# A change to a kernel

A Trainium2 kernel in raw Bass. Each change is traced through the code before it is run; then its result is given, and at the end why.

## The inputs

From the reference program:

~~~python
D_MODEL = 1024
BATCH = 1
SEQ = 256
DEPTH = 2
HEAD_DIM = 64
N_Q_A = 16
N_KV_A = 2
GROUP_A = N_Q_A // N_KV_A
WINDOW = 128
BLOCK = 128
N_H_B = 16
ROT_DIM = HEAD_DIM // 4
ROPE_THETA = 500000.0
D_FF = -(-8 * D_MODEL // (3 * 256)) * 256
N_MIXERS = 2
N_A = (DEPTH + 1) // 2
N_B = DEPTH // 2
QKV_A = (N_Q_A + 2 * N_KV_A) * HEAD_DIM
QKV_B = 3 * N_H_B * HEAD_DIM
EPS = 1e-6
DEPTH_2 = 1
D_MIX = D_MODEL
D_A = D_MIX // 2
D_B = D_MIX - D_A
N_HEADS_A = 8
HEAD_DIM_A = D_A // N_HEADS_A
N_GROUPS_B = 8
GROUP_DIM_B = D_B // N_GROUPS_B
CHUNK = 128
CONV_WIDTH = 31
D_IN = 2 * D_A + 2 * D_B
D_FF_2 = -(-8 * D_MODEL // (3 * 256)) * 256
N_MOD = 6
_drawn_inputs = setup_inputs
def setup_inputs(seed=0):
    out = dict(first_inputs(seed))
    for name, value in second_inputs(seed + 1).items():
        if name != "x":
            out[name + "_2"] = value
    return out
def setup_inputs(seed=0):
    import zlib
    import numpy as np
    out = dict(_drawn_inputs(seed))
    spreads = {}
    factors = {'ada_b': 3.793,
     'norm1_g': 4.121,
     'q_norm_a': 8.0,
     'k_norm_a': 8.0,
     'sinks_a': 6.178,
     'b_in_2': 6.057,
     'a_ln_g_2': 18.811,
     'a_ln_b_2': 43.473,
     'b_conv_b_2': 4.953,
     'b_gn_g_2': 7.866,
     'b_gn_b_2': 40.211,
     'out_norm_a_g_2': 3.547,
     'out_norm_b_g_2': 2.994,
     'a_spatial_b_2': 4.201,
     'norm2_g_2': 4.137,
     'ada_f_b_2': 2.717}
    for name, (base, spread) in spreads.items():
        noise = np.random.default_rng([zlib.crc32(name.encode()), seed]).standard_normal(out[name].shape)
        drawn = base * np.exp(spread * noise) if base else spread * noise
        out[name] = __import__('jax').numpy.asarray(drawn.astype(out[name].dtype))
    for name, factor in factors.items():
        out[name] = (out[name] * factor).astype(out[name].dtype)
    return out
~~~

## The kernel

This version passes the check below. Parts that the changes do not touch are left out, as marked.

~~~python
from contextlib import ExitStack
import numpy as np
import concourse.bass as bass
from concourse import mybir
F32 = mybir.dt.float32
F32R = mybir.dt.float32r
BF16 = mybir.dt.bfloat16
I32 = mybir.dt.int32
ALU = mybir.AluOpType
ACT = mybir.ActivationFunctionType
AX_X = mybir.AxisListType.X
P = 128
D = 1024
T = 256
KT = D // P
HD = 64
# ... lines 17 to 26 left out
ROT = HD // 4
SCALE = HD ** -0.5
# ... lines 29 to 34 left out
    at, out = 0, {}
# ... lines 36 to 46 left out
FOLDED = 10
# ... lines 48 to 59 left out
N_ROWS = sum(n for _, n in ROWS)
ROW_TILES = -(-N_ROWS // P)
ROWS_IN_TILE = [P, COL["gap"] - P, P, N_ROWS - 3 * P]
EARLY_ROWS, LATE_ROWS = (0, 2), (1, 3)
# ... lines 64 to 73 left out
def row_dmas(tiles):
    return sum(2 if name in ("q_norm_a", "k_norm_a") else 1 for name, _, _, tile, _ in row_pieces() if tile in tiles)
# ... lines 76 to 82 left out
C_INVF, C_ROPE, C_KEEP, C_EPS, C_HALFPI, C_ONE = range(6)
def constants():
# ... lines 85 to 89 left out
    half = ROT // 2
# ... lines 91 to 126 left out
def build(nc, a, out):
    ctx = ExitStack()
    with ctx:
# ... lines 130 to 133 left out
        def sem(name):
            return ctx.enter_context(nc.semaphore(name))
# ... lines 136 to 138 left out
        ADA = sb("ADA", [P, 2, 4, 512])
        ACC = sb("ACC", [P, 2, 512])
        X = sb("X", [P, KT, T])
        XH = sb("XH", [P, KT, T], F32R)
        XL = sb("XL", [P, KT, T], F32R)
        TMP = sb("TMP", [P, KT, T])
        CONST = sb("CONST", [P, K_W])
        VC = sb("VC", [P, N_ROWS])
        MOD = sb("MOD", [P, 160])
        COND = sb("COND", [P, 2 * KT])
        PART = sb("PART", [P, 16 * (40 - FOLDED)])
        COEF = sb("COEF", [P, KT])
        STD = sb("STD", [P, 2])
        RSTD = sb("RSTD", [P, 2])
        SQS = sb("SQS", [P, T])
        RB = sb("RB", [P, T])
        XSUM = sb("XSUM", [P, 2])
# ... lines 156 to 160 left out
        with s1:
# ... lines 162 to 164 left out
            POSI = sb("POSI", [P, T], I32, s1)
# ... lines 166 to 172 left out
            QA = sb("QA", [P, 9, T], F32, s1)
# ... lines 174 to 178 left out
            QRS = sb("QRS", [P, 3, 16], F32, s1)
            QN = sb("QN", [P, 4, T], F32, s1)
            QT2 = sb("QT2", [P, 2, T], F32, s1)
            PR = sb("PR", [P, 2, 2, 384], F32, s1)
            PT = sb("PT", [P, 2, 2, 384], F32, s1)
            SM = sb("SM", [P, 2, 6, 4], F32, s1)
            RS_SUM = sb("RS_SUM", [P, 2, 4], F32, s1)
# ... lines 186 to 197 left out
        with s3:
# ... lines 199 to 205 left out
            BSB = sb("BSB", [P, 4, P], F32, s3)
# ... lines 207 to 220 left out
        with s4:
            XO = sb("XO", [P, KT, T], F32, s4)
            OUT = sb("OUT", [P, 2, D], F32, s4)
# ... lines 224 to 226 left out
        EARLY = [ADA[:, :, :, :].rearrange("p h t n -> p (h t) n")] + [
            RAW[:, s0:s0 + 2, :].rearrange("p s (t n) -> p (s t) n", n=512) for s0 in (0, 2)] + [ADA3[:, :, :]]
        M = ps("M", [P, 8, T])
        AUX = ps("AUX", [P, 8, T])
        MB = M[:, :, :].rearrange("p (b h) t -> p b (h t)", h=2)
        AB4 = AUX[:, :, :].rearrange("p (b h) t -> p b (h t)", h=2)
        ADP = AUX[:, 6, 0:16]
        FIRST = [AB4[:, 1, 0:T + 2], AB4[:, 2, 0:T + 2], MB[:, 0, 0:T + 2], MB[:, 1, 0:T + 2]]
        FIRST_BIAS = [AB4[:, 1:3, T], MB[:, 0:2, T]]
        ON_SUMS = [AUX[:, 5, 32:34], AUX[:, 1, 0:2]]
# ... lines 237 to 242 stand in the diff
            return CONST[:, K0["cols"] + i:K0["cols"] + i + 1]
        def vc(name, i, n=1):
            return VC[:, COL[name] + i:COL[name] + i + n]
        def mod(layer, chunk, i, n=1):
            at = layer * 48 + chunk * 8 + i
            return MOD[:, at:at + n]
        IDENT, ROTM, BLK, ONES, TNEG, ONEG = (kc(n) for n in ("ident", "rot", "blk", "ones", "tneg", "oneg"))
        XTOK = TMP[:, :, :].rearrange("p (m a) t -> p m (a t)", m=2)
        landed = [sem(f"landed{i}") for i in range(4)]
        h_ready, l_ready, w_used, bank_done = sem("h_ready"), sem("l_ready"), sem("w_used"), sem("bank_done")
        a_landed = [sem(f"a_landed{i}") for i in range(2)]
        early_landed = [[sem(f"early_landed{i}_{h}") for h in range(2)] for i in range(len(EARLY))]
        a_chain, acc_red, mod_ready, acc_turned, part_ready = (sem(n) for n in ("a_chain", "acc_red", "mod_ready", "acc_turned", "part_ready"))
        x_ready, sq_ready, sq_sum, ssq_ready, std_ready = (sem(n) for n in ("x_ready", "sq_ready", "sq_sum", "ssq_ready", "std_ready"))
        rstd_ready, rstd_spread, coef_ready, t_ready = (sem(n) for n in ("rstd_ready", "rstd_spread", "coef_ready", "t_ready"))
        hh_ready, xin_ready = sem("hh_ready"), sem("xin_ready")
# ... lines 259 to 265 stand in the diff
        masks_ready, ang_v, ang_s, trig_ready, sink_ready, gain_ready = (
            sem(n) for n in ("masks_ready", "ang_v", "ang_s", "trig_ready", "sink_ready", "gain_ready"))
        qa_sq, qa_gain, qa_ssq, qa_std, qa_rs, qa_spread, qa_n, qa_rot, qa_c, qa_t2, qa_q, ks_t, ks_ready, v_turn, v_turned, va_ready = (
            sem(n) for n in ("qa_sq", "qa_gain", "qa_ssq", "qa_std", "qa_rs", "qa_spread", "qa_n", "qa_rot", "qa_c", "qa_t2", "qa_q", "ks_t", "ks_ready", "v_turn", "v_turned", "va_ready"))
        sa_s, sa_m, sa_mr, sa_nm, sa_d, sa_p, sa_e, sa_t, sa_r, sa_pn, sa_tr, sa_ptc, sa_o = (
            sem(n) for n in ("sa_s", "sa_m", "sa_mr", "sa_nm", "sa_d", "sa_p", "sa_e", "sa_t", "sa_r", "sa_pn", "sa_tr", "sa_ptc", "sa_o"))
        qb_ev, sb_z, sb_zp, sb_az, sb_ex, sb_ln, sb_sp, sb_e, sb_a, sb_o = (
            sem(n) for n in ("qb_ev", "sb_z", "sb_zp", "sb_az", "sb_ex", "sb_ln", "sb_sp", "sb_e", "sb_a", "sb_o"))
        mx_in, mx_tril, mx_wt_t, mx_wt, mx_pad, mx_sg, mx_y0, cv_c, dg_ready, dg_used, ug_ready = (
            sem(n) for n in ("mx_in", "mx_tril", "mx_wt_t", "mx_wt", "mx_pad", "mx_sg", "mx_y0", "cv_c", "dg_ready", "dg_used", "ug_ready"))
        cent_ready, gn_copied = sem("cent_ready"), sem("gn_copied")
        v_x, v_g, v_mu, v_c, v_s2, v_sd, v_rs, v_n, v_b = (sem(n) for n in ("v_x", "v_g", "v_mu", "v_c", "v_s2", "v_sd", "v_rs", "v_n", "v_b"))
        gn_c, gn_sq, gn_var, gn_std, gn_rs, gn_spread, gn_n, yb_ready = (
            sem(n) for n in ("gn_c", "gn_sq", "gn_var", "gn_std", "gn_rs", "gn_spread", "gn_n", "yb_ready"))
        sp_done, ya_t, ya_ready = sem("sp_done"), sem("ya_t"), sem("ya_ready")
        on_sq, on_ssq, on_std, on_rs, on_spread, on_t = (sem(n) for n in ("on_sq", "on_ssq", "on_std", "on_rs", "on_spread", "on_t"))
        xo_ready, o_turned, o_copied, o_stored = (sem(n) for n in ("xo_ready", "o_turned", "o_copied", "o_stored"))
# ... lines 283 to 291 left out
        IN_COLS = [3 * DA, 2 * DA, DA, 0]
        def unscaled(n, j):
            return (KT + 1) * (n - 1) + j + 2
        def slot(base, k):
            return (base + k) % 4
# ... lines 297 to 303 stand in the diff
            for name, r, n, tile, at in row_pieces():
                if tile not in tiles:
                    continue
                src = a[name]
                if name in ("q_norm_a", "k_norm_a"):
                    for h in range(2):
                        engine.dma_start(VROWS[at:at + 1, tile, HD * h:HD * h + HD], src).then_inc(loaded, 16)
                    continue
                if name == "ada_f_b" or name == "norm_f_g":
                    view = src.rearrange("(t p) -> t p", p=P)
                elif name == "b_conv_w_2":
                    view = src[0].rearrange("k (j p) -> (k j) p", p=P)
                else:
                    view = src.rearrange("l (t p) -> (l t) p", p=P)
                engine.dma_start(VROWS[at:at + n, tile, :], view[r:r + n, :]).then_inc(loaded, 16)
        block = ctx.enter_context(nc.Block())
        @block.sync
        def _(sp):
            sp.dma_start(CROWS[0:KT, :], a["c"].rearrange("a (t p) -> (a t) p", p=P)).then_inc(crows_in, 16)
            sp.dma_start(CROWS[KT:2 * KT, :], a["c_2"].rearrange("a (t p) -> (a t) p", p=P)).then_inc(crows_in, 16)
            def ada_load(src, col, b, i=0, halves=(0, 1)):
                if not isinstance(col, int):
                    col = sp.snap(col)
                for h in halves:
                    if b == len(EARLY):
                        sp.wait_ge(a_chain, 4 * h + 4)
                    else:
                        sp.wait_ge(a_chain, summed(b - 1, 4 * h + 4) + 8 * i)
                    sp.dma_start(ADA[:, h, :, :], src[:, 4 * h:4 * h + 4, bass.ds(col, 512)]).then_inc(a_landed[h], 16)
            def ada_block(b):
                ada_load(ada_src[b // 12], 512 * (b % 12), b)
# ... lines 335 to 344 stand in the diff
                for q in range(2):
                    sp.dma_start(RAW[:, s, 1024 * q:1024 * q + 1024].rearrange("p (t n) -> p t n", t=2),
                                 src[:, t0 + 2 * q:t0 + 2 * q + 2, col:col + 512]).then_inc(landed[s], 16)
            def load_gate_up(layer, base, k, col, i=0):
# ... lines 349 to 351 left out
                sp.dma_start(view[:, :, 0:256], gate_src[layer][:, t0:t0 + 4, bass.ds(col, 256)]).then_inc(landed[s], 16)
                sp.dma_start(view[:, :, 256:512], up_src[layer][:, t0:t0 + 4, bass.ds(col, 256)]).then_inc(landed[s], 16)
            def load_down(layer, base, k, row, i=0):
# ... lines 355 to 357 left out
                for q in range(2):
                    sp.dma_start(RAW[:, s, 1024 * q:1024 * q + 1024].rearrange("p (t n) -> p t n", t=1),
                                 down_src[layer][:, bass.ds(rows[q], 1), :]).then_inc(landed[s], 16)
            def feed_forward(layer):
                base, (b0, steps) = U0[f"gu{layer}"], GU_BLOCKS[layer]
                def step(i, before, first):
# ... lines 364 to 430 left out
        def _(pool):
            pool.wait_ge(early_landed[3][1], 16)
            pool.dma_start(CTMP[:, :], a["temp"]).then_inc(misc_in, 16)
            for h in range(2):
                pool.dma_start(SINK[:, h, :], a["sinks_a"][0].partition_broadcast(P)).then_inc(misc_in, 16)
            load_rows(pool, LATE_ROWS, late_rows_in)
            def square_sum(n):
                if n >= 2:
                    pool.wait_ge(ssq_ready, n - 1)
                pool.wait_ge(sq_ready, KT * n + 2)
                pool.tensor_tensor(SQS[:, :], TMP[:, 0, :], TMP[:, 1, :], ALU.add).then_inc(sq_sum, 1)
                for j in range(2, 4):
                    pool.wait_ge(sq_ready, KT * n + j + 1)
                    pool.wait_ge(sq_sum, 3 * (n - 1) + j - 1)
                    pool.tensor_tensor(SQS[:, :], SQS[:, :], TMP[:, j, :], ALU.add).then_inc(sq_sum, 1)
# ... lines 446 to 450 left out
            for e in range(2):
                pool.dma_start(BSB[HD * e:HD * e + HD, :, :],
                               a["a_spatial_b_2"][0].rearrange("(j e) t -> e j t", e=2)[e].partition_broadcast(HD)).then_inc(mx_in, 16)
            pool.dma_start(LNG[:, :], a["a_ln_g_2"][0].partition_broadcast(P)).then_inc(mx_in, 16)
            pool.dma_start(LNB[:, :], a["a_ln_b_2"][0].partition_broadcast(P)).then_inc(mx_in, 16)
            pool.dma_start(BV[:, :], a["b_in_2"][0, DA:2 * DA].partition_broadcast(P)).then_inc(mx_in, 16)
            for n in range(5, 7):
                square_sum(n)
# ... lines 459 to 464 stand in the diff
                if base + k >= 4:
                    act.wait_ge(w_used, base + k - 3 + 4 * i)
                act.activation(WH[:, s, :], RAW[:, s, :], ACT.Copy).then_inc(h_ready, 1)
            def wait_tile(stage, group, n, last_unit):
# ... lines 469 to 472 left out
            def norm(n, base=None):
                act.preload_act_table(ACT.Sqrt)
                for j in range(KT):
                    act.wait_ge(x_ready, KT * n + j + 1)
                    if base is not None and j == 0:
                        act.wait_ge(coef_ready, n + 1)
                        shifts = mod(n // 2, 3 * (n % 2), 0, KT).unsqueeze(2).to_broadcast([P, KT, 2])
                        act.activation(UH[:, :, T:T + 2], shifts, ACT.Copy).then_inc(uh_ready, 1)
                    if base is not None:
                        act.activation(UH[:, j, 0:T], X[:, j, :], ACT.Copy, scale=COEF[:, j:j + 1]).then_inc(uh_ready, 1)
                    act.activation(TMP[:, j, :], X[:, j, :], ACT.Square).then_inc(sq_ready, 1)
                if base is not None:
                    high(base, 2)
                act.wait_ge(ssq_ready, n)
                act.activation(STD[:, :], AUX[:, 0, 0:2], ACT.Sqrt, bias=cc(C_EPS)).then_inc(std_ready, 1)
                if base is not None:
# ... lines 489 to 495 stand in the diff
                    else:
                        act.activation(XH[:, j, :], TMP[:, j, :], ACT.Identity, bias=shift).then_inc(hh_ready, 1)
                    if base is not None and j == 3:
                        high(base, 3)
            def feed_forward(layer):
                base, m0, td = U0[f"gu{layer}"], FT * layer, BD[f"gu{layer}"]
                def gates(i, g):
                    for n in range(2):
                        act.wait_ge(bank_done, i * 2 + td + g + 1)
                        act.activation(TMP[:, 2 * g + n, :], M[:, 4 * g + n, :], ACT.Silu).then_inc(silu_ready, 1)
                def product_highs(i, g):
                    for n in range(2):
                        act.wait_ge(midf_ready, i * 4 + m0 + 2 * g + n + 1)
                        act.activation(MHF[:, bass.ds((i * 4 + 2 * g + n) * T, T)], TMP[:, 4 + 2 * g + n, :], ACT.Copy).then_inc(midh_ready, 1)
# ... lines 510 to 512 left out
                act.preload_act_table(ACT.Silu)
# ... lines 514 to 516 left out
                for n in range(2):
                    act.wait_ge(first_scaled, 8 * layer + n + 1)
                    act.activation(TMP[:, n, :], TMP[:, 6 + n, :], ACT.Silu, bias=BI[:, n:n + 1]).then_inc(silu_ready, 1)
# ... lines 520 to 540 left out
                high(base, 1)
                product_highs(4, 1)
                gates(5, 0)
                product_highs(5, 0)
                with act.Fori(0, 2) as i:
# ... lines 546 to 585 stand in the diff
                high(U0["qkv_a"], k)
            def qa_take(i):
                if i == 0:
                    act.wait_ge(w_used, 1)
                else:
# ... lines 591 to 593 left out
                act.activation(QSQ[:, i % 2, :], M[:, QA_PRODUCT[i], :], ACT.Square).then_inc(qa_sq, 1)
# ... lines 595 to 597 left out
                rows = QA[:, 8, :] if i == 0 else QN[:, i % 4, :]
                gain = vc("k_norm_a" if i == 0 else "q_norm_a", 0)
                act.activation(rows, M[:, QA_PRODUCT[i], :], ACT.Copy, scale=gain).then_inc(qa_gain, 1)
            def qa_roots(g):
                n = len(QA_GROUPS[g])
                act.wait_ge(qa_ssq, QA_GROUPS[g][-1] + 1)
                act.activation(QSTD[:, g, 0:4 * n], AUX[:, 2 * (g % 2), 0:4 * n], ACT.Sqrt, bias=cc(C_EPS)).then_inc(qa_std, 1)
            act.wait_ge(gain_ready, 1)
            qa_take(0)
            act.activation(VTURN[:, :], M[:, 1, :], ACT.Copy).then_inc(v_turn, 1)
            qa_roots(0)
            act.wait_ge(v_turned, 1)
            act.activation(VA[:, :, :], M[:, 1, :].rearrange("p (m d) -> p m d", m=2), ACT.Copy).then_inc(va_ready, 1)
            act.wait_ge(rows_turned, 2)
# ... lines 612 to 623 left out
            def sa_exp(b):
# ... lines 625 to 627 left out
                for e in range(2):
                    for blk, lo, hi in ((0, 0, P), (1, P, 3 * P)):
                        root = 4 * (b % 4) + 2 * blk + e
                        act.activation(PR[:, b % 2, e, lo:hi], MB[:, 2 - 2 * (b % 2) + e, lo:hi], ACT.Exp,
                                       scale=QRS[:, 1 + b // 4, root:root + 1],
                                       bias=SM[:, b % 2, 1, 2 * e + blk:2 * e + blk + 1],
                                       accum_out=RS_SUM[:, b % 2, 2 * e + blk:2 * e + blk + 1]).then_inc(sa_p, 1)
                act.wait_ge(sa_d, b + 1)
                act.activation(SM[:, b % 2, 3, :], SM[:, b % 2, 2, :], ACT.Exp).then_inc(sa_e, 1)
            def sa_divide(b):
                act.wait_ge(sa_r, b + 1)
                p = b % 2
                for e in range(2):
                    for blk, lo, hi in ((0, 0, P), (1, P, 3 * P)):
                        act.activation(PR[:, p, e, lo:hi], PR[:, p, e, lo:hi], ACT.Copy,
                                       scale=SM[:, p, 5, 2 * e + blk:2 * e + blk + 1]).then_inc(sa_pn, 1)
# ... lines 644 to 662 left out
            def qb_copy(g):
                if g % 3 < 2:
                    dst, at = (QB, KB)[g % 3], 4 * (g // 3)
                    for n in range(4):
# ... lines 667 to 672 left out
                        act.activation(dst[:, at + n, :], M[:, 4 * (g % 2) + n, :], ACT.Copy,
                                       scale=SCALE if g % 3 == 0 else 1.0).then_inc(qb_ev, 1)
# ... lines 675 to 793 left out
            for j in range(4):
                act.wait_ge(gn_copied, j + 1)
                act.activation(TMP[:, j, :], CV[:, j, :], ACT.Square).then_inc(gn_sq, 1)
            act.wait_ge(gn_var, 1)
            act.activation(GSTD[:, :], AUX[:, 5, 0:16], ACT.Sqrt, bias=cc(C_EPS)).then_inc(gn_std, 1)
            act.preload_act_table(ACT.Silu)
            for j in range(4):
                act.wait_ge(gn_n, j + 1)
                act.activation(SG[:, j, :], CV[:, j, :], ACT.Silu, scale=vc("b_gn_g_2", j), bias=vc("b_gn_b_2", j)).then_inc(yb_ready, 1)
# ... lines 803 to 807 left out
            for q in range(4):
                act.wait_ge(o_turned, q + 1)
                act.activation(OUT[:, q // 2, 512 * (q % 2):512 * (q % 2) + 512], MB[:, q, :], ACT.Copy).then_inc(o_copied, 1)
        @block.vector
        def _(dve):
# ... lines 813 to 817 left out
                dve.tensor_tensor(WL[:, s, :], RAW[:, s, :], WH[:, s, :], ALU.subtract).then_inc(l_ready, 1)
            def ada_sum(b, second, i=0, rows=range(KT)):
                for kt in rows:
                    w = EARLY[b if b < len(EARLY) else 0][:, kt, :]
                    scale = COND[:, KT * second + kt:KT * second + kt + 1]
# ... lines 823 to 838 stand in the diff
                        dve.scalar_tensor_tensor(out=acc, in0=w, scalar=scale, in1=acc,
                                                 op0=ALU.mult, op1=ALU.add).then_inc(a_chain, 1)
                    if kt == KT - 1 and b >= FOLDED:
                        ada_part(b, i)
            def ada_part(b, i):
                turned = ACC[:, 1, :]
                dve.wait_ge(a_chain, summed(b, KT) + 8 * i)
                dve.transpose(turned, ACC[:, 0, :]).then_inc(acc_turned, 1)
# ... lines 847 to 857 stand in the diff
                at = slice(4 * b, 4 * b + 4 * n)
                dve.tensor_tensor(MOD[:, at], ADP[:, 0:4 * n], VC[:, at], ALU.add).then_inc(mod_ready, n)
            def wait_tile(stage, group, n, last_unit):
                if n < 2:
# ... lines 862 to 864 left out
            def add_tile(layer, chunk, j, mods):
                if j == 0:
                    dve.wait_ge(mod_ready, mods)
                dve.scalar_tensor_tensor(out=X[:, j, :], in0=M[:, j, :], scalar=mod(layer, chunk, j), in1=X[:, j, :],
# ... lines 869 to 876 stand in the diff
                dve.scalar_tensor_tensor(out=COEF[:, :], in0=mod(n // 2, 3 * (n % 2) + 1, 0, KT), scalar=1.0,
                                         in1=vc(name, at, KT), op0=ALU.add, op1=ALU.mult).then_inc(coef_ready, 1)
            def shift_low(n):
                shifts = mod(n // 2, 3 * (n % 2), 0, KT).unsqueeze(2).to_broadcast([P, KT, 2])
                dve.wait_ge(uh_ready, unscaled(n, -1))
                dve.tensor_tensor(UL[:, :, T:T + 2], shifts, UH[:, :, T:T + 2], ALU.subtract).then_inc(ul_ready, 1)
            def unscaled_low(n, j):
# ... lines 884 to 887 left out
                dve.scalar_tensor_tensor(out=UL[:, j, 0:T], in0=X[:, j, :], scalar=COEF[:, j:j + 1], in1=UH[:, j, 0:T],
                                         op0=ALU.mult, op1=ALU.subtract).then_inc(ul_ready, 1)
            def scaled(n, j, rows):
                dve.scalar_tensor_tensor(out=TMP[:, j, :], in0=X[:, j, :], scalar=COEF[:, j:j + 1], in1=rows,
                                         op0=ALU.mult, op1=ALU.mult).then_inc(t_ready, 1)
            def scaled_low(n, fill, q):
                dve.wait_ge(hh_ready, KT * fill + q + 1)
                dve.scalar_tensor_tensor(out=XL[:, q, :], in0=TMP[:, q, :], scalar=mod(n // 2, 3 * (n % 2), q),
                                         in1=XH[:, q, :], op0=ALU.add, op1=ALU.subtract).then_inc(xin_ready, 1)
            def root(n):
                dve.wait_ge(std_ready, n + 1)
                dve.reciprocal(RSTD[:, :], STD[:, :]).then_inc(rstd_ready, 1)
            def norm(n):
                coefficients(n)
                root(n)
                dve.wait_ge(coef_ready, n + 1)
                dve.wait_ge(rstd_spread, n + 1)
                for j in range(KT + 2):
                    if j < KT:
                        scaled(n, j, AUX[:, 1, :])
                    if j >= 2 and n < 6:
                        scaled_low(n, 0, j - 2)
            def late_norm(n, base):
                fill = 3 * (n // 2) + 2 * (n % 2)
# ... lines 912 to 914 left out
                for half in range(2):
                    for j in range(4 * half, 4 * half + 6):
                        if j < 4 * half + 4:
                            scaled(n, j, RB[:, :])
                        if j >= 4 * half + 2:
                            scaled_low(n, fill, j - 2)
                    low(base, 2 + half)
            def feed_forward(layer, before):
# ... lines 923 to 925 left out
                def products(i, g):
                    for n in range(2):
# ... lines 928 to 930 left out
                        dve.tensor_tensor(TMP[:, 4 + 2 * g + n, :], TMP[:, 2 * g + n, :], M[:, 4 * g + 2 + n, :],
                                          ALU.mult).then_inc(midf_ready, 1)
# ... lines 933 to 1020 left out
            def add_out(stage, layer, g):
# ... lines 1022 to 1025 left out
                    if g == 1 and n == 1:
                        for j in range(4):
                            unscaled_low(2 * layer + 1, j)
                if g == 1:
                    for j in range(4, 8):
# ... lines 1031 to 1041 stand in the diff
            dve.wait_ge(ang_v, 1)
            dve.tensor_scalar(A0, A3, cc(C_INVF), None, ALU.mult).then_inc(ang_v, 1)
            dve.wait_ge(ang_v, 2)
            dve.tensor_scalar(A1, A0, float(1 / (2 * np.pi)), ROUND, ALU.mult, ALU.add).then_inc(ang_v, 1)
            dve.wait_ge(ang_v, 3)
            dve.tensor_scalar(A2, A1, -ROUND, None, ALU.add).then_inc(ang_v, 1)
            for q, part in enumerate(two_pi_parts()):
                dve.wait_ge(ang_v, 4 + q)
                src, dst = (A0, A1) if q % 2 == 0 else (A1, A0)
                dve.scalar_tensor_tensor(out=dst, in0=A2, scalar=-part, in1=src, op0=ALU.mult, op1=ALU.add).then_inc(ang_v, 1)
            dve.wait_ge(ang_v, 8)
# ... lines 1053 to 1082 stand in the diff
                    first_row(j)
                if j == 4:
# ... lines 1085 to 1090 stand in the diff
            def qa_recip(g):
                n = len(QA_GROUPS[g])
                dve.wait_ge(qa_std, g + 1)
                dve.reciprocal(QRS[:, g, 0:4 * n], QSTD[:, g, 0:4 * n]).then_inc(qa_rs, 1)
            def qa_keys():
                dve.wait_ge(qa_spread, 1)
                dve.tensor_tensor(QN[:, 0, :], QA[:, 8, :], M[:, 2, :], ALU.mult).then_inc(qa_n, 1)
            def qa_rope(i):
# ... lines 1099 to 1102 left out
                dve.tensor_tensor(QA[:, QA_ROWS[i], :], QN[:, i % 4, :], COS[:, :], ALU.mult).then_inc(qa_c, 1)
# ... lines 1104 to 1106 left out
                dve.tensor_tensor(QT2[:, i % 2, :], AUX[:, 4, :], SIN[:, :], ALU.mult).then_inc(qa_t2, 1)
            def qa_add(i):
                dve.wait_ge(qa_t2, i + 1)
                dve.tensor_tensor(QA[:, QA_ROWS[i], :], QA[:, QA_ROWS[i], :], QT2[:, i % 2, :], ALU.add).then_inc(qa_q, 1)
# ... lines 1111 to 1176 left out
            for b in range(8):
# ... lines 1178 to 1185 left out
                half = KT // 2 * (b % 2)
# ... lines 1187 to 1232 left out
            for t in range(8):
# ... lines 1234 to 1244 left out
                if t < 4:
                    half = KT // 2 * (t % 2)
# ... lines 1247 to 1320 left out
            for j in range(4):
                dve.wait_ge(sp_done, j // 2 + 1)
                bias = BSB[:, j, :].unsqueeze(1).to_broadcast([P, 2, P])
# ... lines 1324 to 1373 left out
        def _(pe):
# ... lines 1375 to 1378 left out
            def unit(base, k, i, taus, kts, x_of, first, last, by_rows=None, between=None):
# ... lines 1380 to 1382 left out
                if by_rows is not None and not last:
                    for q, kt in enumerate(kts):
                        xh, xl = x_of(kt)
                        pe.wait_ge(hh_ready, KT * by_rows + kt + 1)
                        for n, (tau, col) in enumerate(taus):
                            cols = slice(q * width + col, q * width + col + P)
                            pe.matmul(M[:, tau, :], WH[:, s, cols], xh, start=first and q == 0 and tau % 2 == 0, stop=False,
                                      skip_group_check=True)
# ... lines 1391 to 1445 left out
            def values(base, k, kts, col, width, outs, first, last):
                s = slot(base, k)
                pe.wait_ge(l_ready, base + k + 1)
                row = 2048 // len(kts)
                for m in range(2):
                    for q, kt in enumerate(kts):
                        rows = slice(m * P, m * P + P)
                        wh, wl = (w[:, s, q * row + col:q * row + col + width] for w in (WH, WL))
                        start = first and q == 0 and outs[m][1]
                        ends = last and q == len(kts) - 1
                        pe.matmul(outs[m][0], XH[:, kt, rows], wh, start=start, stop=False, skip_group_check=True)
                        pe.matmul(outs[m][0], XL[:, kt, rows], wh, start=False, stop=False, skip_group_check=True)
                        mm = pe.matmul(outs[m][0], XH[:, kt, rows], wl, start=False, stop=ends, skip_group_check=True)
                    if m == 1:
                        mm.then_inc(w_used, 1)
                    elif last and width == 512:
                        mm.then_inc(bank_done, 1)
            def fold_reduce(f):
                n = len(FOLDS[f])
                pe.wait_ge(part_ready, FOLDS[f][-1] + 1 - FOLDED)
                pe.wait_ge(mod_ready, FOLDS[f][0])
                at = 16 * (FOLDS[f][0] - FOLDED)
                parts = PART[:, at:at + 16 * n].rearrange("p (x r) -> p r x", r=4)
                for r in range(4):
                    mm = pe.matmul(ADP[32 * r:32 * r + 32, 0:4 * n], kc("sel", 32), parts[:, r, :], start=True, stop=True)
# ... lines 1471 to 1480 stand in the diff
                mm = token_means(AUX[:, 0, 0:2], TMP[:, j, :], ONES[:, 0:1], j == 4, j == KT - 1)
                if j == KT - 1:
                    mm.then_inc(ssq_ready, 1)
            def norm_sums(n):
# ... lines 1485 to 1487 left out
                token_means(AUX[:, 0, 0:2], SQS, ONES[:, 0:1], False, False)
                for j in range(6, KT):
                    mean_square(n, j)
            def norm_spread(n):
                pe.wait_ge(rstd_ready, n + 1)
                spread(AUX[:, 1, :], RSTD, 0).then_inc(rstd_spread, 1)
            def norm(n, blocks=()):
                norm_sums(n)
                for b in blocks:
                    ada_reduce(b)
                norm_spread(n)
            def token_means(sums, squares, columns, first, last):
                n = columns.shape[1]
                for m in range(2):
                    mm = pe.matmul(sums[:, n * m:n * m + n], squares[:, m * P:(m + 1) * P], columns,
# ... lines 1503 to 1540 left out
            def down_unit(base, k, x_of, order, set0_free, first, ending, i=0):
                s = slot(base, k)
                pe.wait_ge(l_ready, base + k + 1 + 4 * i)
                for at, n in enumerate(order):
                    if set0_free is not None and n == 0:
                        pe.wait_ge(midf_ready, set0_free)
                    for q in range(2):
                        xh, xl = x_of(2 * k + q)
                        cols = slice(q * D + n * P, q * D + n * P + P)
                        mm = three(M[:, n, :], WH[:, s, cols], WL[:, s, cols], xh, xl, first and q == 0 and n % 2 == 0, False)
                    if at == KT - 1:
                        mm.then_inc(w_used, 1)
                    elif ending and n % 2 == 1:
                        mm.then_inc(bank_done, 1)
            pe.wait_ge(const_in, 16)
            pe.wait_ge(crows_in, 32)
            pe.transpose(AUX[:, 0, 0:2 * KT], CROWS[:, :], IDENT[0:2 * KT, 0:2 * KT]).then_inc(c_turned, 1)
            def turn_rows(tiles):
                for r in tiles:
# ... lines 1560 to 1591 stand in the diff
                pe.wait_ge(qa_sq, i + 1)
                if i == first and g == 1:
                    pe.wait_ge(vc_ready, ROW_TILES)
                if i == first and g == 2:
                    pe.wait_ge(qa_std, 1)
                at = 4 * (i - first)
                token_means(AUX[:, 2 * (g % 2), at:at + 4], QSQ[:, i % 2, :], BLK[:, 0:P:HD], i == first, True).then_inc(qa_ssq, 1)
            def spread_key_roots():
                pe.wait_ge(qa_rs, 1)
                for e in range(2):
                    mm = spread(M[HD * e:HD * e + HD, 2, :], QRS[:, 0, :], e, 2)
                mm.then_inc(qa_spread, 1)
            def qa_turn(i):
# ... lines 1605 to 1611 left out
                pe.matmul(AUX[:, 4, :], ROTM, QN[:, i % 4, :], start=True, stop=True).then_inc(qa_rot, 1)
            def swap_keys():
                pe.wait_ge(qa_q, 1)
                pe.matmul(AUX[:, 4, :], CTMP[:, T0["swap"]:T0["swap"] + P], QA[:, 8, :], start=True, stop=True).then_inc(ks_t, 1)
            pe.wait_ge(rest_in, 16)
            pe.wait_ge(kv_low_ready, 1)
# ... lines 1618 to 1670 left out
            def sa_rows(b):
# ... lines 1672 to 1680 left out
                for e in range(2):
                    mm = pe.matmul(outs[e][:, P:2 * P], VA[:, 1, kv], PT[:, b % 2, e, 2 * P:3 * P], start=False, stop=True,
                                   skip_group_check=True)
# ... lines 1684 to 1776 left out
            def project(c):
                k, at = 6 + c // 4, c % 4
                lower, kts = k % 2 == 0, range(4 * (k % 2), 4 * (k % 2) + 4)
# ... lines 1780 to 1858 left out
            def tap(k):
                for j in range(4):
                    pe.wait_ge(dg_ready, 4 * k + j + 1)
                    pe.matmul(AUX[:, j, :], WSP[:, 4 * (k % 2) + j, :], Y0[:, j, k:k + T], start=k == 0 and j % 2 == 0, stop=False,
                              skip_group_check=True).then_inc(dg_used, 1)
# ... lines 1864 to 1940 left out
~~~

## The check

Each version is built for the chip and then run in the instruction-level simulator with its race detector on. The run must end, and the outputs must be finite and agree with the reference within bounds. A version can fail by a data race, a semaphore race, a deadlock, NaN or inf, wrong values, a read of memory that it has not written, or a refusal by the build. The simulator fills memory that was never written with NaN and refuses most reads of bytes that still belong to an earlier tile.

## Change 1, to the kernel above

~~~diff
--- before.py
+++ after.py
@@ -237,6 +237,8 @@
         ON_SPREAD = [AUX[:, 4, :], AUX[:, 0, :]]
         GN_SPREAD = [AUX[:, q, :] for q in (6, 7, 4, 5)]
         YA = VX[:, :, :].rearrange("p m d -> p (m d)").rearrange("p (j t) -> p j t", t=T)
+        XN_TOK = [rows[:, :, :, :].rearrange("p a e n -> p (a e n)")[:, 0:D] for rows in (PR, PT)]
+        XN = [M[:, 2 + j, :] for j in range(6)] + [AUX[:, j, :] for j in range(2)]
         def kc(name, n=P):
             return CONST[:, K0[name]:K0[name] + n]
         def cc(i):
@@ -259,7 +261,8 @@
         uh_ready, ul_ready, rb_ready, bi_ready, first_scaled = (sem(n) for n in ("uh_ready", "ul_ready", "rb_ready", "bi_ready", "first_scaled"))
         silu_ready, midf_ready, midh_ready, mid_ready = (sem(n) for n in ("silu_ready", "midf_ready", "midh_ready", "mid_ready"))
         kv_landed = [sem(f"kv_landed{h}") for h in range(2)]
-        kv_high, kv_low_ready, xv_ready = sem("kv_high"), sem("kv_low_ready"), sem("xv_ready")
+        kv_high, kv_low_ready, xn_ready, xn_turned, xv_ready = (
+            sem(n) for n in ("kv_high", "kv_low_ready", "xn_ready", "xn_turned", "xv_ready"))
         crows_in, const_in, rest_in, early_rows_in, late_rows_in, x_in, pos_in, misc_in = (
             sem(n) for n in ("crows_in", "const_in", "rest_in", "early_rows_in", "late_rows_in", "x_in", "pos_in", "misc_in"))
         c_turned, cond_ready, rows_turned, vc_ready, x_turned = (sem(n) for n in ("c_turned", "cond_ready", "rows_turned", "vc_ready", "x_turned"))
@@ -297,7 +300,7 @@
         def landed_by(base, k, i):
             return 32 * ((base + k) // 4 + 1 - (slot(base, k) == 0)) + 32 * i
         def summed(b, kt):
-            return KT * (b if b < 2 else b - 2) + kt
+            return KT * b + kt - (KT // 2 if b >= 3 else 0)
         def acc_slot(b):
             return b % 2 if b < len(EARLY) else 0
         def load_rows(engine, tiles, loaded):
@@ -335,10 +338,8 @@
             def unit_free(base, k, i=0):
                 if base + k >= 4:
                     sp.wait_ge(l_ready, base + k - 3 + 4 * i)
-                elif k < 2:
-                    sp.wait_ge(a_chain, summed(1, KT))
                 else:
-                    sp.wait_ge(acc_red, 3)
+                    sp.wait_ge(a_chain, KT * (2 + k // 2))
             def load_square(base, k, src, col, half=None):
                 unit_free(base, k)
                 s, t0 = slot(base, k), 4 * (k % 2 if half is None else half)
@@ -459,6 +460,7 @@
         @block.scalar
         def _(act):
             act.dma_start(CONST[:, 0:KEPT_EARLY], a["kept"][:, 0:KEPT_EARLY]).then_inc(const_in, 16)
+            act.dma_start(POSI[:, :], a["positions"][0].partition_broadcast(P)).then_inc(pos_in, 16)
             def high(base, k, i=0):
                 s = slot(base, k)
                 act.wait_ge(landed[s], landed_by(base, k, i))
@@ -489,7 +491,7 @@
                     act.wait_ge(rstd_spread, n + 1)
                     act.activation(RB[:, :], AUX[:, 1, :], ACT.Copy).then_inc(rb_ready, 1)
                 for j in range(KT):
-                    act.wait_ge(t_ready, KT * n + j + 1)
+                    act.wait_ge(t_ready, KT * (n - 1) + j + 1)
                     shift = mod(n // 2, 3 * (n % 2), j)
                     if n == 6:
                         act.activation(XO[:, j, :], TMP[:, j, :], ACT.Identity, bias=shift).then_inc(xo_ready, 1)
@@ -546,40 +548,41 @@
                     for k in range(2, 6):
                         high(base, k, i)
                 high(base, 10)
+            load_rows(act, EARLY_ROWS, early_rows_in)
             act.wait_ge(c_turned, 1)
             act.activation(COND[:, :], AUX[:, 0, 0:2 * KT], ACT.Silu).then_inc(cond_ready, 1)
-            act.dma_start(POSI[:, :], a["positions"][0].partition_broadcast(P)).then_inc(pos_in, 16)
-            load_rows(act, EARLY_ROWS, early_rows_in)
             act.dma_start(CONST[:, KEPT_EARLY:K_W], a["kept"][:, KEPT_EARLY:K_W]).then_inc(rest_in, 16)
             def columns(tiles):
                 for r in tiles:
                     n = ROWS_IN_TILE[r]
                     turned = AUX[:, 2 + r // 2, (r % 2) * P:(r % 2) * P + n]
                     act.activation(VC[:, r * P:r * P + n], turned, ACT.Copy).then_inc(vc_ready, 1)
-            act.wait_ge(rows_turned, 1)
-            columns(EARLY_ROWS)
-            for j in range(KT):
-                act.wait_ge(x_turned, j // 2 + 1)
-                act.activation(X[:, j, :], M[:, j, :], ACT.Copy).then_inc(x_ready, 1)
-            for m, junk in enumerate((PR, PT)):
-                act.activation(junk[:, :, :, :].rearrange("p a e n -> p (a e n)")[:, 0:D], XTOK[:, m, :], ACT.Square,
-                               accum_out=XSUM[:, m:m + 1]).then_inc(sq_ready, KT // 2)
-            act.preload_act_table(ACT.Sqrt)
-            act.wait_ge(sq_ready, KT)
-            act.activation(STD[:, :], XSUM[:, :], ACT.Sqrt, scale=1.0 / D, bias=cc(C_EPS)).then_inc(std_ready, 1)
             act.wait_ge(ang_v, 10)
             act.activation(SIN[:, :], ANG[:, 0, :], ACT.Sin).then_inc(ang_s, 1)
             act.activation(COS[:, :], ANG[:, 1, :], ACT.Sin, bias=cc(C_HALFPI)).then_inc(ang_s, 1)
             act.preload_act_table(ACT.Sqrt)
+            act.wait_ge(x_in, 16)
+            for m in range(2):
+                act.activation(XN_TOK[m], XTOK[:, m, :], ACT.Square, accum_out=XSUM[:, m:m + 1]).then_inc(sq_ready, KT // 2)
+            act.wait_ge(sq_ready, KT)
+            act.activation(STD[:, :], XSUM[:, :], ACT.Sqrt, scale=1.0 / D, bias=cc(C_EPS)).then_inc(std_ready, 1)
+            for j in range(KT):
+                act.wait_ge(x_turned, j // 2 + 1)
+                act.activation(X[:, j, :], M[:, j, :], ACT.Copy).then_inc(x_ready, 1)
+            act.wait_ge(rstd_ready, 1)
+            for m in range(2):
+                act.activation(XN_TOK[m], XTOK[:, m, :], ACT.Copy, scale=RSTD[:, m:m + 1]).then_inc(xn_ready, 1)
+            act.wait_ge(rows_turned, 1)
+            columns(EARLY_ROWS)
             def kv_half(h, ready):
                 act.wait_ge(kv_landed[h], 16)
                 at = slice(1024 * h, 1024 * h + 1024)
                 act.activation(WH[:, 0, at], RAW[:, 0, at], ACT.Copy).then_inc(ready, 1)
             kv_half(0, kv_high)
+            act.wait_ge(xn_turned, 1)
             act.wait_ge(coef_ready, 1)
             for j in range(KT):
-                act.wait_ge(t_ready, j + 1)
-                act.activation(XH[:, j, :], TMP[:, j, :], ACT.Identity, scale=COEF[:, j:j + 1], bias=mod(0, 0, j)).then_inc(hh_ready, 1)
+                act.activation(XH[:, j, :], XN[j], ACT.Identity, scale=COEF[:, j:j + 1], bias=mod(0, 0, j)).then_inc(hh_ready, 1)
                 if j == 1:
                     kv_half(1, h_ready)
             for k in range(1, 4):
@@ -823,16 +826,19 @@
                     if b < len(EARLY):
                         if kt % 4 == 0:
                             dve.wait_ge(early_landed[b][kt // 4], 16)
-                    elif kt % 4 == 0:
-                        dve.wait_ge(a_landed[kt // 4], 16 * (b + 1 - len(EARLY)) + 16 * i)
+                        first = kt == (4 if b == 3 else 0)
+                    else:
+                        if kt % 4 == 0:
+                            dve.wait_ge(a_landed[kt // 4], 16 * (b + 1 - len(EARLY)) + 16 * i)
+                        first = kt == 0
                     acc = ACC[:, acc_slot(b), :]
-                    if kt == 0 and b > FOLDED:
+                    if first and b > FOLDED:
                         dve.wait_ge(acc_turned, b - FOLDED + i)
-                    elif kt == 0 and b >= len(EARLY):
+                    elif first and b >= len(EARLY):
                         dve.wait_ge(acc_red, b)
-                    elif kt == 0 and b >= 2:
+                    elif first and b >= 2:
                         dve.wait_ge(acc_red, b - 1)
-                    if kt == 0:
+                    if first:
                         dve.tensor_scalar(acc, w, scale, None, ALU.mult).then_inc(a_chain, 1)
                     else:
                         dve.wait_ge(a_chain, summed(b, kt) + 8 * i)
@@ -847,11 +853,16 @@
                 dve.wait_ge(acc_turned, b - FOLDED + 1 + i)
                 dve.reduce_sum(PART[:, bass.ds(i * 16 + 16 * (b - FOLDED), 16)], turned.rearrange("p (x r) -> p x r", r=32),
                                AX_X).then_inc(part_ready, 1)
+            def early_bias():
+                dve.wait_ge(vc_ready, len(EARLY_ROWS))
+                dve.wait_ge(acc_red, 3)
+                dve.tensor_tensor(MOD[:, 0:12], ADP[:, 0:12], VC[:, 0:12], ALU.add).then_inc(mod_ready, 3)
+                dve.wait_ge(acc_red, 4)
+                dve.tensor_tensor(MOD[:, 12:16], AUX[:, 4, 0:4], VC[:, 12:16], ALU.add).then_inc(mod_ready, 1)
             def ada_bias(b):
                 dve.wait_ge(acc_red, b + 1)
                 at = slice(4 * b, 4 * b + 4)
-                sums = M[:, 3, 0:4] if b == 2 else ADP[:, 0:4]
-                dve.tensor_tensor(MOD[:, at], sums, VC[:, at], ALU.add).then_inc(mod_ready, 1)
+                dve.tensor_tensor(MOD[:, at], ADP[:, 0:4], VC[:, at], ALU.add).then_inc(mod_ready, 1)
             def fold_bias(f):
                 b, n = FOLDS[f][0], len(FOLDS[f])
                 dve.wait_ge(acc_red, FOLDED + f + 1)
@@ -869,8 +880,11 @@
                                          op0=ALU.mult, op1=ALU.add).then_inc(x_ready, 1)
             def coefficients(n):
                 dve.wait_ge(mod_ready, MODS_BY_NORM[n])
-                if n > 0:
-                    dve.wait_ge(t_ready, KT * n)
+                if n > 1:
+                    dve.wait_ge(t_ready, KT * (n - 1))
+                if n == 1:
+                    dve.wait_ge(xv_ready, KT)
+                    dve.wait_ge(hh_ready, KT)
                 if n == 1:
                     dve.wait_ge(vc_ready, ROW_TILES)
                 name, at = GAINS[n]
@@ -1031,11 +1045,6 @@
                         unscaled_low(2 * layer + 1, j)
             dve.wait_ge(const_in, 16)
             dve.tensor_copy(IDB[:, :], IDENT).then_inc(masks_ready, 1)
-            dve.wait_ge(cond_ready, 1)
-            ada_sum(0, 0)
-            ada_sum(1, 0)
-            dve.wait_ge(vc_ready, len(EARLY_ROWS))
-            ada_bias(0)
             dve.wait_ge(pos_in, 16)
             A0, A1, A2, A3 = (ANG[:, q, :] for q in range(4))
             dve.tensor_copy(A3, POSI[:, :]).then_inc(ang_v, 1)
@@ -1053,30 +1062,28 @@
             dve.tensor_scalar(A0, A0, 3.1415925, -3.1415925, ALU.min, ALU.max).then_inc(ang_v, 1)
             dve.wait_ge(ang_v, 9)
             dve.scalar_tensor_tensor(out=A1, in0=A0, scalar=-1.0, in1=A0, op0=ALU.mult, op1=ALU.min).then_inc(ang_v, 1)
-            ada_bias(1)
+            dve.wait_ge(cond_ready, 1)
+            ada_sum(0, 0)
+            ada_sum(1, 0)
             root(0)
-            dve.wait_ge(x_ready, KT)
-            dve.wait_ge(rstd_spread, 1)
-            for j in range(KT):
-                dve.tensor_tensor(TMP[:, j, :], X[:, j, :], AUX[:, 1, :], ALU.mult).then_inc(t_ready, 1)
+            ada_sum(2, 0)
             dve.wait_ge(ang_s, 2)
             dve.tensor_scalar(COS[:, :], COS[:, :], cc(C_ROPE), cc(C_KEEP), ALU.mult, ALU.add).then_inc(trig_ready, 1)
-            dve.tensor_scalar(vc("q_norm_a", 0), vc("q_norm_a", 0), SCALE, None, ALU.mult).then_inc(gain_ready, 1)
-            ada_bias(2)
+            ada_sum(3, 0, rows=range(4, 8))
             def kv_low(h, high_ready, ready):
                 dve.wait_ge(high_ready, 1)
                 at = slice(1024 * h, 1024 * h + 1024)
                 dve.tensor_tensor(WL[:, 0, at], RAW[:, 0, at], WH[:, 0, at], ALU.subtract).then_inc(ready, 1)
             def first_row(j):
-                dve.wait_ge(t_ready, j + 1)
-                dve.tensor_scalar(QA[:, j, :], TMP[:, j, :], COEF[:, j:j + 1], mod(0, 0, j), ALU.mult, ALU.add).then_inc(xv_ready, 1)
+                dve.tensor_scalar(QA[:, j, :], XN[j], COEF[:, j:j + 1], mod(0, 0, j), ALU.mult, ALU.add).then_inc(xv_ready, 1)
             def first_low(j):
                 dve.wait_ge(xv_ready, j + 1)
                 dve.wait_ge(hh_ready, j + 1)
                 dve.tensor_tensor(XL[:, j, :], QA[:, j, :], XH[:, j, :], ALU.subtract).then_inc(xin_ready, 1)
             kv_low(0, kv_high, kv_low_ready)
-            ada_bias(3)
+            early_bias()
             coefficients(0)
+            dve.wait_ge(xn_turned, 1)
             dve.wait_ge(coef_ready, 1)
             for j in range(KT + 1):
                 if j < KT:
@@ -1085,6 +1092,7 @@
                     kv_low(1, h_ready, l_ready)
                 if j >= 1:
                     first_low(j - 1)
+            dve.tensor_scalar(vc("q_norm_a", 0), vc("q_norm_a", 0), SCALE, None, ALU.mult).then_inc(gain_ready, 1)
             base = U0["qkv_a"]
             for k in range(1, 4):
                 low(base, k)
@@ -1471,10 +1479,11 @@
                 mm.then_inc(acc_red, 1)
             def ada_reduce(b):
                 pe.wait_ge(a_chain, summed(b, KT))
-                if b > 0:
+                if b > 3:
                     pe.wait_ge(mod_ready, b)
+                at = 4 * b if b < 3 else 0
                 for j in range(4):
-                    mm = pe.matmul(AUX[:, 6, j:j + 1], ACC[:, acc_slot(b), j * P:(j + 1) * P], cc(C_ONE), start=True, stop=True)
+                    mm = pe.matmul(AUX[:, 6, at + j:at + j + 1], ACC[:, acc_slot(b), j * P:(j + 1) * P], cc(C_ONE), start=True, stop=True)
                 mm.then_inc(acc_red, 1)
             def mean_square(n, j):
                 pe.wait_ge(sq_ready, KT * n + j + 1)
@@ -1560,32 +1569,37 @@
                     n = ROWS_IN_TILE[r]
                     mm = pe.transpose(AUX[:, 2 + r // 2, (r % 2) * P:(r % 2) * P + n], VROWS[0:n, r, :], IDENT[0:n, 0:n])
                 mm.then_inc(rows_turned, 1)
-            pe.wait_ge(early_rows_in, 16 * row_dmas(EARLY_ROWS))
-            turn_rows(EARLY_ROWS)
+            ada_reduce(0)
             pe.wait_ge(x_in, 16)
             for j in range(KT):
                 for m in range(2):
                     mm = pe.transpose(M[:, j, m * P:(m + 1) * P], XTOK[:, m, j * P:(j + 1) * P], IDENT)
                 if j % 2 == 1:
                     mm.then_inc(x_turned, 1)
-            ada_reduce(0)
+            pe.wait_ge(early_rows_in, 16 * row_dmas(EARLY_ROWS))
+            turn_rows(EARLY_ROWS)
             ada_reduce(1)
-            def ada_direct(b, sums, half):
-                pe.wait_ge(early_landed[b][half], 16)
-                for kt in range(4 * half, 4 * half + 4):
+            pe.wait_ge(x_ready, KT)
+            for m in range(2):
+                pe.wait_ge(xn_ready, m + 1)
+                for j in range(KT):
+                    mm = pe.transpose(XN[j][:, m * P:(m + 1) * P], XN_TOK[m][:, j * P:(j + 1) * P], IDENT)
+            mm.then_inc(xn_turned, 1)
+            def ada_direct(kts):
+                for kt in kts:
                     for j in range(4):
-                        mm = pe.matmul(sums[:, j:j + 1], EARLY[b][:, kt, j * P:(j + 1) * P], COND[:, kt:kt + 1],
-                                       start=kt == 0 and j == 0, stop=kt == KT - 1, skip_group_check=True)
-                if half == 1:
-                    mm.then_inc(acc_red, 1)
+                        pe.matmul(AUX[:, 4, j:j + 1], EARLY[3][:, kt, j * P:(j + 1) * P], COND[:, kt:kt + 1],
+                                  start=kt == 0 and j == 0, stop=False, skip_group_check=True)
             pe.wait_ge(cond_ready, 1)
-            pe.wait_ge(x_ready, 4)
-            ada_direct(2, M[:, 3, :], 0)
-            ada_direct(2, M[:, 3, :], 1)
-            norm_spread(0)
-            pe.wait_ge(mod_ready, 2)
-            ada_direct(3, ADP, 0)
-            ada_direct(3, ADP, 1)
+            pe.wait_ge(early_landed[3][0], 16)
+            ada_direct(range(0, 2))
+            ada_reduce(2)
+            ada_direct(range(2, 4))
+            pe.wait_ge(a_chain, summed(3, KT))
+            for j in range(4):
+                mm = pe.matmul(AUX[:, 4, j:j + 1], ACC[:, acc_slot(3), j * P:(j + 1) * P], cc(C_ONE), start=False, stop=True,
+                               skip_group_check=True)
+            mm.then_inc(acc_red, 1)
             base = U0["qkv_a"]
             def qa_mean(i):
                 g, first = [(g, t[0]) for g, t in enumerate(QA_GROUPS) if i in t][0]
~~~

### Trace

1. Hunks in order.
   - XN_TOK (PR, PT, first 1024 floats) and XN (M rows 2–7, AUX rows 0–1) are named.
   - Semaphores `xn_ready` and `xn_turned` are added.
   - `summed` becomes KT*b + kt, less 4 from b=3.
   - `unit_free` waits on a_chain 16 or 24.
   - The POSI load moves to the head of the scalar queue.
   - The scalar norm's t_ready wait becomes KT*(n-1)+j+1.
   - Scalar prologue: the row loads move up, Sin comes before the squares, XN_TOK is written scaled by RSTD, and XH is made from XN.
   - `ada_sum` gains a `first` flag.
   - `early_bias` replaces ada_bias 0–3.
   - `coefficients` gets new waits.
   - Vector prologue: blocks 2 and half of 3 are now summed there, TMP = X*AUX row 1 is gone, and `gain_ready` moves later.
   - `ada_reduce` writes columns 4b for b<3.
   - PE prologue: reordered, with XN transposes added, `ada_direct` reduced to kt 0–3 of block 3 into AUX row 4, and `norm_spread(0)` removed.

2. a_chain counts. Blocks 0, 1 and 2 give 8 each, so 24; block 3 runs rows 4–7 and gives 28. `summed(3, KT)` = 24+8-4 = 28. At kt=5 the wait is 24+5-4 = 25, which is the value after the first row. Block 4 starts at 28: summed(4,1) = 29. The counts agree.

3. RAW reuse. EARLY[1] is slots 0–1 and EARLY[2] is slots 2–3. `KT * (2 + k // 2)` gives 16 for k=0,1 (blocks 0,1 summed) and 24 for k=2,3 (block 2 summed). Block 2 is no longer read by PE, so the old acc_red 3 wait has no remaining reader to cover.

4. ACC slots. Block 2 reuses slot 0 after acc_red 1, block 3 reuses slot 1 after acc_red 2, and block 4 reuses slot 0 after acc_red 4. PE increments in the order reduce 0, 1, 2, then the block 3 tail, so each wait covers the right reader.

5. Do the sums survive `start=True` in one bank? ada_reduce 0–2 write columns 0–3, 4–7 and 8–11 of AUX row 6. The Trainium skill's PSUM page says the first matmul's flag clears bits of the bank, not data, so the earlier columns keep their values. The block 3 group is in AUX row 4, in another bank (rows 4–5), and starts once at kt=0, j=0. ada_reduce(2) between its halves touches rows 6–7 only. The tail accumulates with start=False.

6. Prologue cycle search.
   - Scalar waits ang_v 10; vector reaches it from const_in and pos_in alone, and pos_in is now issued at the head.
   - Vector waits cond_ready, which scalar sets before the angle wait.
   - PE's ada_reduce(0) needs a_chain 8, and the x transposes follow.
   - root(0) needs std_ready 1, which scalar sets before its x_turned wait.
   - PE needs x_ready 8, then xn_ready 1 and 2; scalar needs rstd_ready 1 for those, and root(0) gives it.
   - early_bias needs vc_ready 2 and acc_red 4, and scalar and PE reach them without a vector wait beyond a_chain 28.
   No cycle is printed in the prologue.

7. XN bytes. PR and PT are written by Square, then by Copy after `act.wait_ge(sq_ready, KT)`. PE reads them after xn_ready, and both scalar and vector later wait xn_turned 1. M rows 2–7 are overwritten only after `pe.wait_ge(x_ready, KT)`. AUX row 0's earlier reader (COND) is behind cond_ready, which vector saw before a_chain 8. Both uses are ordered.

8. Could scalar's XH loop and vector's `first_row` meet in a bank? Both read XN[j] after xn_turned and coef_ready, with nothing between them. The skill's PSUM page counts reads against reads as a collision on the chip. Whether the race detector counts two reads is not shown, so this stays a possible fault that depends on timing.

9. `gain_ready` moves behind the first rows. Scalar waits for it only before qa_take(0), and vector has waited vc_ready 2 in early_bias. MOD is read after `mod_ready`, which early_bias raises by 3 and then 1 to 4; ada_reduce(4) waits mod_ready 4. These hold.

10. Removed blocks and their increments. Eight t_ready increments vanish with the TMP loop. The readers are shifted: scalar by `KT * (n - 1) + j + 1`, and coefficients by `KT * (n - 1)` for n>1, with n=1 covered by xv_ready and hh_ready. The t_ready count balances.

11. `norm_spread(0)` is removed too. It contained `spread(AUX[:, 1, :], RSTD, 0).then_inc(rstd_spread, 1)`, the only printed increment of that semaphore, one per call. Were its readers shifted? Scalar norm still has `act.wait_ge(rstd_spread, n + 1)`, shown as unchanged context in the same hunk that shifts t_ready. Vector norm still has `dve.wait_ge(rstd_spread, n + 1)`.

12. Run it by hand. After the prologue rstd_spread is 0 (formerly 1). At norm 1, vector's root(1) raises rstd_ready to 2, PE's norm_spread(1) passes `pe.wait_ge(rstd_ready, n + 1)`, and rstd_spread becomes 1. Scalar's norm(1) waits for 2. The next increment is norm_spread(2), which waits rstd_ready 3, hence std_ready 3 from scalar's own norm(2), behind the blocked wait. Scalar never goes on; RB, XH and the products behind it never come. At the last norm, n=6 would want 7 where at most 6 can be given.

13. Could an unseen line supply the missing increment? The earlier version's count was 1 at norm 0 and 2 at norm 1 with that call in place. Left-out lines are the same in both versions, so the total is short by exactly one.

14. Weighing. The rstd_spread shortfall holds on every schedule and should stop the run at norm 1. The read pair of step 8 comes earlier in the run but is uncertain. The forecast is a hang: scalar waits for rstd_spread 2 while it stands at 1.

Verdict before the run: it deadlocks (chance of passing: 4 in 100).

### Result

The version failed with a data race.

~~~text
PsumBankConflict: PSUM bank conflict (core 0): Activation READ(M) and the earlier DVE READ(M) both use PSUM bank 1, partitions 0-31, and nothing orders them: the earlier instruction is DVE instruction #47 and engine Activation is only synchronized with DVE instructions through #45.
Prior Instruction I-2717 : DVE TensorScalarPtr out=[dt.float32@QA_set+256:[[2304, 128], [1, 256]]] in=[dt.float32@M_set+768:[[2048, 128], [1, 256]], dt.float32@COEF_set+1:[[8, 128], [1, 1]], dt.float32@MOD_set+1:[[160, 128], [1, 1]]] op0=AluOpType.mult reverse0=False op1=AluOpType.add reverse1=False apply_transpose=False is_tensor_scalar_addr=False is_scalar_tensor_tensor=False is_tensor_tensor_scan=False negate_second_output=False  update:S[xv_ready]++1
Current Instruction I-1010 : ACT Activation wait:S[coef_ready]>=1 out=[dt.float32r@XH_set:[[2048, 128], [1, 256]]] in=[dt.float32@M_set+512:[[2048, 128], [1, 256]], dt.float32@MOD_set:[[160, 128], [1, 1]], dt.float32@COEF_set:[[8, 128], [1, 1]], 0] func=ActivationFunctionType.Identity  update:S[hh_ready]++1
~~~

## Trying a fix

Step 8 found it: Activation I-1010 reads XN[0] while DVE I-2717 reads XN[1], both in M's bank 1; Activation is synchronized only through DVE #45. Scalar must wait until `first_row` has finished the bank's pair. Step 11's missing `rstd_spread` count is restored at its producer, covering every reader.

~~~diff
--- before.py
+++ after.py
@@ -583,4 +583,5 @@
             act.wait_ge(coef_ready, 1)
             for j in range(KT):
+                act.wait_ge(xv_ready, 2 * (j // 2) + 2)
                 act.activation(XH[:, j, :], XN[j], ACT.Identity, scale=COEF[:, j:j + 1], bias=mod(0, 0, j)).then_inc(hh_ready, 1)
                 if j == 1:
@@ -1500,5 +1501,5 @@
             def norm_spread(n):
                 pe.wait_ge(rstd_ready, n + 1)
-                spread(AUX[:, 1, :], RSTD, 0).then_inc(rstd_spread, 1)
+                spread(AUX[:, 1, :], RSTD, 0).then_inc(rstd_spread, 2 if n == 1 else 1)
             def norm(n, blocks=()):
                 norm_sums(n)
~~~

Each bank holds an even row and its odd partner, so waits of 2, 4, 6 and 8 put both vector reads before scalar's. Vector issues `first_row(j)` before `first_low(j - 1)`, so no cycle forms. At norm 1 `rstd_spread` goes from 0 to 2, and later norms again meet n + 1. The remaining risk is an unseen `t_ready` reader or a later bank conflict; passing is likelier than not. Chance of passing: 77 in 100.

The patched version passed the check.

The run confirms that both edits together pass the check; it was not run on a chip. The `xv_ready` wait orders the conflicting reads in all four `XN` banks, so it cures the fault and keeps the change's direct reads of `XN`. It gives up the overlap in which scalar could read one row while vector reads that row or its bank partner. The `rstd_spread` increment was not run alone, so its need rests on the printed count. The call that runs `norm_spread(1)` stands in left-out lines.

## Why change 1 failed

The deciding rule comes from the message, and the Trainium skill's PSUM page states it too: two engines may not touch one bank and quadrant at once, reads against reads included. Before the change both loops read `TMP` in SBUF, and in that stretch only vector read the spread row in PSUM.

A chip would meet the same fault if the reads overlapped: the page measured a `PSUM_COLLISION` error and wrong data for a ScalarE read together with a VectorE read.

The trace in hindsight. Step 8 found the right pair and then let it go: "Whether the race detector counts two reads is not shown, so this stays a possible fault that depends on timing." It had just cited the page's statement that reads collide, and nothing in the code ordered these two, so lucky timing could not excuse them. It asked rightly whether the two loops meet in a bank, but it did not name the rows: rows 2 and 3 share bank 1, so reads at different `j` conflict too.

Step 14 ranked the hang first, although step 8's reads come in the prologue, before norm 1. The `rstd_spread` arithmetic of steps 11 to 13 recounts correctly for the printed waits. No run showed that hang: the conflict stopped the failing version first, and the patched version gives 2 at norm 1, so its waits at `n + 1` are met.

To carry over. When a change moves an operand shared by ScalarE and VectorE from SBUF to PSUM, list each engine's accesses by bank and quadrant. Where the two engines share both, require a semaphore that orders them, even where both only read and name different rows.
